# A change to a kernel

A Trainium2 kernel in Tile for eight cores. Each change is traced through the code before it is run; then its result is given, and at the end why.

## The inputs

From the reference program:

~~~python
D_MODEL = 1024
BATCH = 1
SEQ = 1024
DEPTH = 2
GROUP_WIDTH = D_MODEL // 2
D_MIX = 3 * GROUP_WIDTH
BLOCK = 128
RMS_EPS = 1e-6
NEG_INF = -1e30
MLA_HEADS = 8
MLA_NOPE_DIM = 64
MLA_ROPE_DIM = 32
MLA_QK_DIM = MLA_NOPE_DIM + MLA_ROPE_DIM
MLA_V_DIM = 64
MLA_Q_LORA = 256
MLA_KV_LORA = 128
ROPE_THETA = 10000.0
CONV_DIM = GROUP_WIDTH
CONV_WIDTH = 3
SWA_HEADS = 8
SWA_KV_HEADS = 2
SWA_GROUP = SWA_HEADS // SWA_KV_HEADS
SWA_HEAD_DIM = 64
SWA_WINDOW = 128
IN_SPLITS = (
    MLA_Q_LORA, MLA_KV_LORA, MLA_ROPE_DIM, GROUP_WIDTH,
    CONV_DIM, CONV_DIM, CONV_DIM, GROUP_WIDTH,
    SWA_HEADS * SWA_HEAD_DIM, SWA_KV_HEADS * SWA_HEAD_DIM,
    SWA_KV_HEADS * SWA_HEAD_DIM, GROUP_WIDTH,
)
IN_COLS = sum(IN_SPLITS)
kernel_name = "hymba_mla_shortconv_swa_hybrid"
_drawn_inputs = setup_float32
def setup_float32(seed: int = 0) -> dict:
    key = jax.random.key(0)
    ks = jax.random.split(key, 14)
    f32 = jnp.float32
    def nrm(k, shape, scale):
        return jax.random.normal(k, shape, f32) * scale
    def gain(k, n):
        return 1.0 + 0.02 * jax.random.normal(k, (DEPTH, n), f32)
    return {
        "x": jax.random.normal(ks[0], (BATCH, SEQ, D_MODEL), f32),
        "norm_g": gain(ks[1], D_MODEL),
        "w_in": nrm(ks[2], (DEPTH, D_MODEL, IN_COLS), D_MODEL ** -0.5),
        "mla_q_a_norm": gain(ks[3], MLA_Q_LORA),
        "mla_w_qb": nrm(ks[4], (DEPTH, MLA_Q_LORA, MLA_HEADS * MLA_QK_DIM), MLA_Q_LORA ** -0.5),
        "mla_kv_a_norm": gain(ks[5], MLA_KV_LORA),
        "mla_w_kvb": nrm(ks[6], (DEPTH, MLA_KV_LORA, MLA_HEADS * (MLA_NOPE_DIM + MLA_V_DIM)), MLA_KV_LORA ** -0.5),
        "mla_q_norm": gain(ks[7], MLA_QK_DIM),
        "mla_k_norm": gain(ks[8], MLA_QK_DIM),
        "conv_w": nrm(ks[9], (DEPTH, CONV_WIDTH, CONV_DIM), CONV_WIDTH ** -0.5),
        "swa_q_norm": gain(ks[10], SWA_HEAD_DIM),
        "swa_k_norm": gain(ks[11], SWA_HEAD_DIM),
        "swa_sinks": nrm(ks[12], (DEPTH, SWA_HEADS), 0.5),
        "w_out": nrm(ks[13], (DEPTH, D_MIX, D_MODEL), D_MIX ** -0.5),
    }
def setup_float32(seed=0):
    import zlib
    import numpy as np
    out = dict(_drawn_inputs(seed))
    spreads = {}
    factors = {'norm_g': 2.693,
     'mla_q_a_norm': 8.0,
     'mla_kv_a_norm': 8.0,
     'mla_q_norm': 8.0,
     'mla_k_norm': 8.0,
     'swa_q_norm': 8.0,
     'swa_k_norm': 8.0,
     'swa_sinks': 200.0}
    for name, (base, spread) in spreads.items():
        noise = np.random.default_rng([zlib.crc32(name.encode()), seed]).standard_normal(out[name].shape)
        drawn = base * np.exp(spread * noise) if base else spread * noise
        out[name] = __import__('jax').numpy.asarray(drawn.astype(out[name].dtype))
    for name, factor in factors.items():
        out[name] = (out[name] * factor).astype(out[name].dtype)
    return out
def setup_inputs():
    return {k: jnp.asarray(v).astype(jnp.bfloat16) for k, v in setup_float32(0).items()}
~~~

## The kernel

This version passes the check below. Parts that the changes do not touch are left out, as marked.

~~~python
import numpy as np
import ml_dtypes
import concourse.bass as bass
import concourse.tile as tile
from concourse import mybir
from concourse.libnrt import PhysicalAddress, get_dma_mask_from_physical, logical_to_physical_core_id
from concourse.kernels.custom_comms.operand import DstId, remote_transfer
A = mybir.AluOpType
F = mybir.ActivationFunctionType
BF = mybir.dt.bfloat16
H = mybir.dt.float16
F32 = mybir.dt.float32
X = mybir.AxisListType.X
POOL = mybir.EngineType.Pool
GROUPS = [list(range(8))]
EPS = 1e-6
# ... lines 17 to 20 left out
def _tables():
# ... lines 22 to 26 left out
    blk = np.zeros((128, 128), np.float32)
# ... lines 28 to 45 left out
    flag = np.repeat((np.arange(8) >= 2).astype(np.float32), 128)[:, None]
    t["rope"] = np.concatenate([co, co, -si, si, flag], axis=1).astype(np.float32)
# ... lines 48 to 50 left out
def kernel(tc, ins, outs):
# ... lines 52 to 59 left out
    vpid = nc.vector.partition_id()
    from contextlib import ExitStack
    with ExitStack() as es:
        cp = es.enter_context(tc.sbuf_pool(name="const", bufs=1))
        wp = es.enter_context(tc.sbuf_pool(name="w", bufs=1))
        ap_ = es.enter_context(tc.sbuf_pool(name="act", bufs=1))
        sp = es.enter_context(tc.sbuf_pool(name="small", bufs=2))
# ... lines 67 to 73 stand in the diff
        nc.scalar.dma_start(out=gx[:, 0, :], in_=ins["norm_g"][0:1, :].to_broadcast([128, 1024]))
        S_ = K()
        S_.ga = cp.tile([128, 6], BF, name="ga")
        nc.scalar.dma_start(out=S_.ga[:, 0:4], in_=ins["mla_q_a_norm"].rearrange("l (c p) -> p (l c)", p=128))
        nc.scalar.dma_start(out=S_.ga[:, 4:6], in_=ins["mla_kv_a_norm"].rearrange("l p -> p l"))
        c128 = cp.tile([128, 4, 128], BF, name="c128")
        nc.scalar.dma_start(out=c128[:].rearrange("p a b -> p (a b)"), in_=D["c128"][:, :])
        ident, blk, maskq, maskt = (c128[:, i, :] for i in range(4))
        maskw = cp.tile([128, 512], BF, name="maskw")
        nc.vector.memset(maskw[:, 0:384], 0.0)
        nc.vector.tensor_copy(out=maskw[:, 384:512], in_=maskq)
        ident16 = cp.tile([128, 128], H, name="ident16")
        nc.vector.tensor_copy(out=ident16[:], in_=ident)
        epst = cp.tile([128, 1], F32, name="epst")
        nc.vector.memset(epst[:], EPS)
        onec = cp.tile([128, 1], BF, name="onec")
        nc.vector.memset(onec[:], 1.0)
        rope = cp.tile([128, 65], F32, name="rope")
        flag = rope[:, 64:65]
        bias = [cp.tile([128, 4, 256], BF, name=f"bias{b}") for b in range(2)]
        W = [K(), K()]
        prev_dma = []
        def wload(out, in_, eng=None):
            d = (eng or nc.sync).dma_start(out=out, in_=in_)
            if len(prev_dma) >= 4:
                tc.add_manual_dep(d.ins, prev_dma[-4].ins.name,
                                  mybir.DependencyInfo(mybir.DependencyClass.Sync, mybir.DependencyReason.DATA),
                                  reason="pace")
            prev_dma.append(d)
            return d
        def load_weights(l, part):
            w = W[l]
            win = w_in[l].rearrange("(k p) n -> p k n", p=128)
            if part == 0:
                w.lat = wp.tile([128, 8, 416], BF, name=f"wlat{l}")
                w.qb = wp.tile([128, 2, 768], BF, name=f"wqb{l}")
# ... lines 110 to 114 left out
            elif part == 1:
                w.sq = wp.tile([128, 8, 256], BF, name=f"wsq{l}", tag="wsq")
                w.skv = wp.tile([128, 8, 2, 64], BF, name=f"wskv{l}", tag="wskv")
# ... lines 118 to 224 left out
        def prep_diag(l):
            w = W[l]
            w.dg = cp.tile([128, 2, 3, 128], H, name=f"dg{l}")
            for m in range(2):
                for j in range(3):
                    nc.gpsimd.tensor_scalar(out=w.dg[:, m, j, :], in0=ident16[:], scalar1=w.cwf[:, m, j:j + 1],
                                            scalar2=None, op0=A.mult)
# ... lines 232 to 244 left out
        def rsqrt(out_, in_, scale, bias_ap):
            t = sp.tile(list(in_.shape), F32, name="rs_t", tag=f"rs{in_.shape[-1]}")
            nc.scalar.activation(out=t[:], in_=in_, func=F.Ln, bias=bias_ap, scale=scale)
            nc.scalar.activation(out=out_, in_=t[:], func=F.Exp, scale=-0.5)
        def arms():
            for arm in tc.SwitchCoreId([POOL], n=512):
                me = arm.logical % 8
# ... lines 252 to 260 left out
        def pair_send(name, dst, dst_slot, src_of):
            with tc.collective(replica_groups=GROUPS, shared_outs=[dst[:]], sems=1, stream="pair",
                               alternate_barrier_sems=True) as cc:
                for me, target, arm in arms():
                    tr = []
                    for d in range(2):
# ... lines 267 to 269 left out
                        tr.append(remote_transfer(dst_ids=[DstId(rid=pa.rid, pnc=pa.pnc)], dma_engine_mask=mask,
                                                  remote_sem=cc.sems[0].sem, src=src_of(d), dst=dst_slot(me & 1)))
                    cc.remote_dma_fused(tr)
                cc.wait_inc(cc.sems[0], 16, acquire=[dst[:]], expected_ns=2500)
        def one_send(dst, src, to, stream, wide=False):
            with tc.collective(replica_groups=GROUPS, shared_outs=[dst[:]], sems=1, stream=stream,
                               alternate_barrier_sems=True) as cc:
                for me, target, arm in arms():
                    pa, mask = target(to(me))
                    assert not wide or mask.bit_count() == 16
                    cc.remote_dma_fused([remote_transfer(
                        dst_ids=[DstId(rid=pa.rid, pnc=pa.pnc)], dma_engine_mask=mask if wide else low8(mask),
                        remote_sem=cc.sems[0].sem, src=src[:], dst=dst[:])])
                cc.wait_inc(cc.sems[0], 16 if wide else 8, acquire=[dst[:]], expected_ns=2500)
        def chip(dst, src, **pat):
            with tc.collective(replica_groups=GROUPS, shared_outs=[dst[:]], sems=1, stream="chip",
                               alternate_barrier_sems=True) as cc:
                n = cc.remote_dma_broadcast_einops(dst[:], src[:], remote_sem=cc.sems[0], **pat)
                cc.wait_inc(cc.sems[0], n, acquire=[dst[:]])
        qkv_s = ap_.tile([128, 8, 258], H, name="qkv_s")
        nc.vector.memset(qkv_s[:, :, 256:258], 1.0)
        kTm = ap_.tile([128, 1024], H, name="kTm")
        nc.vector.memset(kTm[96:97, :], 1.0)
        tpar = nc.tensor.partition_id() % 2
        E_ = mybir.EngineType
        es.enter_context(tc.manual_schedule(engines={E_.PE, E_.Activation, E_.DVE, E_.Pool}))
        def gate_a(ps, shape):
            xc = ap_.tile(shape, H, name="gxc", tag="gxc", bufs=3)
            nc.vector.tensor_scalar(out=xc[:], in0=ps, scalar1=-40.0, scalar2=None, op0=A.max)
            return xc
        def gate_b(xc, shape):
            t = ap_.tile(shape, F32, name="gt", tag="gt", bufs=1)
            nc.scalar.activation(out=t[:], in_=xc[:], func=F.Exp, scale=-1.0)
            nc.scalar.activation(out=t[:], in_=t[:], func=F.Ln, bias=1.0)
            s = ap_.tile(shape, H, name="gs16", tag="gs16", bufs=2)
            nc.scalar.activation(out=s[:], in_=t[:], func=F.Exp, scale=-1.0)
            return s
        def gate_c(xc, s, shape, name):
            g = ap_.tile(shape, H, name=name, tag=name)
            nc.vector.tensor_tensor(out=g[:], in0=xc[:], in1=s[:], op=A.mult)
            return g
        warm = cp.tile([128, 512], H, name="warm")
        nc.vector.memset(warm[:], 0.0)
        def heat(n):
            pw = psF([128, 512])
            for _ in range(n):
                nc.tensor.matmul(pw[:], lhsT=warm[:, 0:128], rhs=warm[:], start=True, stop=True)
        heat(8)
        x_cur = x_bf
        for l in range(2):
            w = W[l]
            ss = sp.tile([128, 3], F32, name="ss")
            if l == 0:
# ... lines 323 to 336 stand in the diff
            hown = ap_.tile([128, 8, 128], H, name="hown", tag="hown")
            for n in range(2):
                pt = psF([128, 4, 128], H)
                for k in range(4):
                    nc.tensor.transpose(pt[:, k, :], hr[n][:, k * 128:(k + 1) * 128], ident16[:])
                if n == 0:
                    nc.vector.tensor_copy(out=hown[:, 0:4], in_=pt[:])
                else:
                    nc.scalar.copy(out=hown[:, 4:8], in_=pt[:])
            h2 = ap_.tile([128, 2, 8, 128], H, name="h2", tag="h2")
            pair_send("h", h2, lambda s: h2[:, s], lambda d: hown[:])
# ... lines 348 to 350 left out
            else:
                xg = wp.tile([128, 8, 1024], BF, name="xg", tag="wo", bufs=2)
            pl = psF([128, 3, 128])
            pm = psF([128, 64])
# ... lines 355 to 363 left out
            lsq = ap_.tile([128, 3, 128], BF, name="lsq", tag="lsq")
            nc.scalar.activation(out=lsq[:], in_=pl[:], func=F.Square)
            lat = ap_.tile([128, 3, 128], H, name="lat", tag="lat")
            for m in (2, 0, 1):
                nc.vector.tensor_scalar(out=lat[:, m, :], in0=pl[:, m, :], scalar1=w.glf[:, m:m + 1], scalar2=None,
                                        op0=A.mult)
            def gm_mm(a, b):
# ... lines 371 to 377 stand in the diff
            nc.tensor.matmul(pm[:, 33:34], lhsT=lsq[:, 2, :], rhs=onec[:], start=True, stop=True)
            nc.tensor.matmul(pm[:, 32:33], lhsT=lsq[:, 0, :], rhs=onec[:], start=True, stop=False)
            nc.tensor.matmul(pm[:, 32:33], lhsT=lsq[:, 1, :], rhs=onec[:], start=False, stop=True)
            pkvs = [psF([128, 4, 128]) for n in range(2)]
            for n in range(2):
                nc.tensor.matmul(pkvs[n][:], lhsT=lat[:, 2, :], rhs=w.kvb[:, n * 512:(n + 1) * 512],
                                 start=True, stop=True)
            pqs = []
            for n in range(2):
                pq = psF([128, 4, 96])
                for m in range(2):
                    nc.tensor.matmul(pq[:], lhsT=lat[:, m, :], rhs=w.qb[:, m, n * 384:(n + 1) * 384],
                                     start=(m == 0), stop=(m == 1))
                pqs.append(pq)
            if l == 1:
                gm_mm(3, 8)
            else:
                heat(5)
            mkr = sp.tile([128, 34], F32, name="mkr")
            nc.vector.tensor_copy(out=mkr[:], in_=pm[:, 0:34])
            eq = sp.tile([128, 1], F32, name="eq")
            nc.vector.tensor_scalar(out=eq[:], in0=mkr[:, 32:33], scalar1=EPS / 256, scalar2=EPS * EPS, op0=A.mult,
                                    op1=A.add)
            rkv = sp.tile([128, 1], F32, name="rkv")
            rsqrt(rkv[:], mkr[:, 33:34], 1.0 / 128, epst[:])
# ... lines 403 to 411 left out
            for n in range(2):
                nc.scalar.activation(out=qkv_s[:, 4 * n:4 * n + 4, 192:256], in_=pkvs[n][:, :, 64:128], func=F.Copy,
                                     scale=rkv[:])
# ... lines 415 to 436 left out
            rsqrt(rk[:], st[:, 8:16], 1.0 / 96, ek[:])
            qrope(1)
            nc.vector.tensor_reduce(out=st[:, 0:8], in_=sqq[:], axis=X, op=A.add)
            rq = sp.tile([128, 8], F32, name="rq")
            rsqrt(rq[:], st[:, 0:8], 1.0 / 96, eq[:])
            rkk = sp.tile([128, 8], F32, name="rkk")
            nc.vector.tensor_scalar(out=rkk[:], in0=rk[:], scalar1=rkv[:], scalar2=None, op0=A.mult)
            for n in range(2):
                hs = slice(4 * n, 4 * n + 4)
                nc.vector.tensor_tensor(out=qkv_s[:, hs, 96:160], in0=pkvs[n][:, :, 0:64],
                                        in1=rkk[:, hs].unsqueeze(2).to_broadcast([128, 4, 64]), op=A.mult)
            nc.vector.tensor_tensor(out=qkv_s[:, :, 160:192], in0=kt[:].unsqueeze(1).to_broadcast([128, 8, 32]),
                                    in1=rk[:].unsqueeze(2).to_broadcast([128, 8, 32]), op=A.mult)
            nc.vector.tensor_tensor(out=q1[:], in0=q1[:], in1=q2[:], op=A.add)
            for n in range(2):
                hs = slice(4 * n, 4 * n + 4)
                nc.vector.tensor_tensor(out=qkv_s[:, hs, 0:64], in0=pqs[n][:, :, 0:64],
                                        in1=rq[:, hs].unsqueeze(2).to_broadcast([128, 4, 64]), op=A.mult)
            nc.vector.tensor_tensor(out=qkv_s[:, :, 64:96], in0=q1[:],
                                    in1=rq[:].unsqueeze(2).to_broadcast([128, 8, 32]), op=A.mult)
            qkv = ap_.tile([128, 8, 258], H, name="qkv", tag="qkv")
            chip(qkv, qkv_s, rearrange="R p S f -> S p R f")
            def proj_mm(pc, wt, ms=(0, 1)):
                for m in ms:
                    for k in range(8):
# ... lines 462 to 481 stand in the diff
                                                   in1=bias[b][:, hh, :], scale=-1.0, scalar=w.nsink[:, hh:hh + 1],
                                                   op0=A.add, op1=A.min, accum_out=nms[:, hh:hh + 1])
                tmp = sp.tile([128, 4], F32, name="tmps")
                nc.vector.tensor_tensor(out=tmp[:], in0=nms[:], in1=w.nsink, op=A.subtract)
                SW[b] = (sb, nms, tmp)
            def swaexp(b):
                sb, nms, tmp = SW[b]
                ls = sp.tile([128, 4], F32, name="ls")
                p = ap_.tile([128, 4, 256], H, name="pswa", tag="pswa")
                for hh in range(4):
                    nc.scalar.activation(out=p[:, hh, :], in_=sb[:, hh, :], func=F.Exp, scale=-1.0,
                                         bias=nms[:, hh:hh + 1], accum_out=ls[:, hh:hh + 1])
                es_ = sp.tile([128, 4], F32, name="es_")
                nc.scalar.activation(out=es_[:], in_=tmp[:], func=F.Exp)
                SW[b] = (p, ls, es_)
# ... lines 497 to 508 stand in the diff
                pTs_ = ap_.tile([128, 8, 128], H, name="pTs_", tag="pTs_")
                for g in range(2):
                    pt = psF([128, 4, 128])
                    for i in range(4 * g, 4 * g + 4):
                        nc.tensor.matmul(pt[:, i % 4, :], lhsT=p[:, i // 2, (i % 2) * 128:(i % 2) * 128 + 128],
                                         rhs=dl[:, i // 2, :], start=True, stop=True)
                    if g == 0:
                        nc.vector.tensor_copy(out=pTs_[:, 0:4], in_=pt[:])
                    else:
                        nc.scalar.copy(out=pTs_[:, 4:8], in_=pt[:])
                SW[b] = pTs_
            def swa3(b):
                pTs_ = SW[b]
                po = psF([128, 2, 128])
                for hi in range(2):
                    for m in range(2):
                        for kb in range(2):
                            nc.tensor.matmul(po[64 * hi:64 * hi + 64, m, :], lhsT=vS[:, b + kb, :],
                                             rhs=pTs_[:, 2 * (2 * hi + m) + kb, :], start=(kb == 0), stop=(kb == 1))
                SW[b] = po
            def swa4(b):
                po = SW[b]
                nc.vector.tensor_tensor(out=yos[:, b], in0=po[:], in1=gsw[:, :, b * 128:(b + 1) * 128],
# ... lines 532 to 567 stand in the diff
            rsqrt(rsq_[:].rearrange("p a b -> p (a b)"), pmq[:].rearrange("p a b -> p (a b)"), 1.0, epst[:])
# ... lines 569 to 574 stand in the diff
            ptq = psF([128, 1024], H)
            ptk = psF([128, 1024], H)
            def tr(dst, c0, b0):
                for b in range(b0, b0 + 4):
                    nc.tensor.transpose(dst[0:96, b * 128:(b + 1) * 128], qkv[:, b, c0:c0 + 96], ident16[:])
            def ev(dst, src, hf, g):
                cs = slice(hf * 512, (hf + 1) * 512)
# ... lines 582 to 633 stand in the diff
                    nc.tensor.matmul(pn[0:1, i * 128:(i + 1) * 128], lhsT=nms_[t][:, i:i + 1], rhs=ident16[:],
                                     start=True, stop=True)
                nc.scalar.copy(out=qT[96:97, t * 256:(t + 1) * 256], in_=pn[0:1, 0:256])
            pTs = {}
            def sexp(t):
                for jp in range(t + 1):
                    ps = psF([128, 512])
                    last = jp == t
                    for u in range(2):
                        j = 2 * jp + u
                        kk_ = kTm[0:97, j * 128:(j + 1) * 128]
                        if not last:
                            nc.tensor.matmul(ps[:, u * 256:u * 256 + 256], lhsT=kk_, rhs=qT[0:97, t * 256:t * 256 + 256],
                                             start=True, stop=True)
                        else:
                            q0 = j * 128
                            nc.tensor.matmul(ps[:, u * 256:u * 256 + 128], lhsT=ident, rhs=maskt, start=True,
                                             stop=False)
                            nc.tensor.matmul(ps[:, u * 256:u * 256 + 128], lhsT=kk_, rhs=qT[0:97, q0:q0 + 128],
                                             start=False, stop=True)
                            if u == 0:
                                nc.tensor.matmul(ps[:, 128:256], lhsT=kk_, rhs=qT[0:97, q0 + 128:q0 + 256],
                                                 start=True, stop=True)
                    n = 384 if last else 512
                    pT = ap_.tile([128, 512], H, name="pT", tag="pT", bufs=8)
                    nc.scalar.activation(out=pT[:, 0:n], in_=ps[:, 0:n], func=F.Exp)
                    pTs[t, jp] = pT
            def pv_mm(t):
                po = psF([128, 2, 66])
                for i in range(2):
                    qb = 2 * t + i
                    for j in range(qb + 1):
                        c0 = 256 if j == 2 * t + 1 else (j % 2) * 256 + i * 128
                        nc.tensor.matmul(po[:, i, :], lhsT=pTs[t, j // 2][:, c0:c0 + 128], rhs=qkv[:, j, 192:258],
                                         start=(j == 0), stop=(j == qb))
                rl = sp.tile([128, 2, 1], F32, name="rl")
# ... lines 670 to 717 stand in the diff
            py = psF([128, 2, 256])
            for m in range(2):
# ... lines 720 to 777 stand in the diff
                        for me, target, arm in arms():
                            pa, mask = target(0)
                            cc.remote_dma_fused([remote_transfer(
                                dst_ids=[DstId(rid=pa.rid, pnc=pa.pnc)], dma_engine_mask=mask,
                                remote_sem=cc.sems[n].sem, src=x_new[:, a:b], dst=xg[:, me, a:b])])
                            if me == 0:
                                tot = 0
# ... lines 785 to 788 left out
                with tc.If(pid == 0):
                    for a, b in cuts:
                        nc.sync.dma_start(out=out[:, a:b].rearrange("(r p) d -> p r d", p=128), in_=xg[:, :, a:b])
            x_cur = x_new
~~~

## The check

Each version is built for the chip and then run in the instruction-level simulator with its race detector on. The run must end, and the outputs must be finite and agree with the reference within bounds. A version can fail by a data race, a semaphore race, a deadlock, NaN or inf, wrong values, a read of memory that it has not written, or a refusal by the build. The simulator fills memory that was never written with NaN and refuses most reads of bytes that still belong to an earlier tile. Tile gives a tile its slot at its first write; tiles of one tag take their slots in the order in which the code first writes them, while other ready work may be reordered; a deadlock over slots is found when the kernel is built.

## Change 1, to the kernel above

~~~diff
--- before.py
+++ after.py
@@ -67,7 +67,9 @@
         pp = es.enter_context(tc.psum_pool(name="ps", bufs=1))
         nc.scalar.preload_act_table_set("natural_log_exp_and_others")
         def psF(shape, dt=F32):
-            return pp.tile(shape, dt, name="psF", tag="F", bufs=8)
+            return pp.tile(shape, dt, name="psF", tag="F", bufs=6)
+        def psG(shape, dt=F32):
+            return pp.tile(shape, dt, name="psG", tag="G", bufs=2)
         x_bf = ap_.tile([128, 1024], BF, name="x_bf")
         nc.sync.dma_start(out=x_bf[:], in_=x_in)
         gx = cp.tile([128, 2, 1024], BF, name="gx")
@@ -323,14 +325,20 @@
                 xgf = ap_.tile([128, 1024], F32, name="xgf", tag="xgf")
             for i, (a, b) in enumerate(((0, 512), (512, 768), (768, 1024))):
                 junk = ap_.tile([128, 512], BF, name="junk", tag="junk")
-                nc.scalar.activation(out=junk[:, 0:b - a], in_=x_cur[:, a:b], func=F.Square, accum_out=ss[:, i:i + 1])
-            for n in range(2):
-                sl = slice(n * 512, (n + 1) * 512)
-                nc.vector.tensor_tensor(out=xgf[:, sl], in0=x_cur[:, sl], in1=gx[:, l, sl], op=A.mult)
+                nc.scalar.activation(out=junk[:, 0:b - a], in_=x_cur[:, a:b], func=F.Square, scale=1.0 / 32,
+                                     accum_out=ss[:, i:i + 1])
             sst = sp.tile([128, 1], F32, name="sst")
-            nc.vector.tensor_reduce(out=sst[:], in_=ss[:], axis=X, op=A.add)
+            def xg_mul(a, b):
+                nc.vector.tensor_tensor(out=xgf[:, a:b], in0=x_cur[:, a:b], in1=gx[:, l, a:b], op=A.mult)
+            if l == 0:
+                xg_mul(0, 512)
+                xg_mul(512, 768)
+            nc.vector.tensor_scalar(out=sst[:], in0=ss[:, 0:1], scalar1=ss[:, 1:2], scalar2=EPS, op0=A.add, op1=A.add)
+            if l == 1:
+                xg_mul(512, 768)
+            xg_mul(768, 1024)
             r = sp.tile([128, 1], F32, name="r")
-            rsqrt(r[:], sst[:], 1.0 / 1024, epst[:])
+            rsqrt(r[:], ss[:, 2:3], 1.0, sst[:])
             hr = [ap_.tile([128, 512], H, name=f"hr{n}", tag=f"hr{n}") for n in range(2)]
             nc.vector.tensor_scalar(out=hr[0][:], in0=xgf[:, 0:512], scalar1=r[:], scalar2=None, op0=A.mult)
             nc.scalar.activation(out=hr[1][:], in_=xgf[:, 512:1024], func=F.Copy, scale=r[:])
@@ -371,7 +379,7 @@
                 for k in range(a, b):
                     nc.tensor.matmul(pg[:], lhsT=hown[:, k, :], rhs=w.gm[:, k, :], start=(k == 0), stop=(k == 7))
             if l == 1:
-                pg = psF([128, 512])
+                pg = psG([128, 512])
                 gm_mm(0, 3)
             else:
                 heat(2)
@@ -462,20 +470,23 @@
                         nc.tensor.matmul(pc[:, m], lhsT=wt[:, k, m * 128:(m + 1) * 128], rhs=h2[:, :, k, :],
                                          start=(k == 0), stop=(k == 7))
             def ptile():
-                return psF([128, 2, 2, 128])
+                return psG([128, 2, 2, 128])
             def fl(pc):
                 return pc[:].rearrange("p m b c -> p m (b c)")
             yoc = ap_.tile([128, 2, 2, 128], BF, name="yoc", tag="yoc")
             yos = ap_.tile([128, 2, 2, 128], H, name="yos", tag="yos")
             SW = {}
-            def swa1(b):
-                nms = sp.tile([128, 4], F32, name="nms")
+            def swa1_pe(b):
                 pss = [psF([128, 2, 256]) for i in range(2)]
                 for m in range(2):
                     for i in range(2):
                         lo = 64 * i
                         nc.tensor.matmul(pss[i][:, m, :], lhsT=qT2[lo:lo + 64, m, b, :],
                                          rhs=kT[lo:lo + 64, b * 128:b * 128 + 256], start=True, stop=True)
+                SW[b] = pss
+            def swa1_dv(b):
+                pss = SW[b]
+                nms = sp.tile([128, 4], F32, name="nms")
                 sb = ap_.tile([128, 4, 256], F32, name="sb", tag="sb")
                 for hh in (0, 2, 1, 3):
                     nc.vector.tensor_tensor_reduce(out=sb[:, hh, :], in0=pss[hh // 2][:, hh % 2, :],
@@ -497,12 +508,12 @@
             def swa1b(b):
                 p, ls, es_ = SW[b]
                 nc.vector.tensor_tensor(out=ls[:], in0=ls[:], in1=es_[:], op=A.add)
-                rls = sp.tile([128, 4], F32, name="rls")
-                nc.vector.reciprocal(out=rls[:], in_=ls[:])
+                rls = sp.tile([128, 4], H, name="rls")
+                with nc.allow_low_precision(reason="scales an fp16 identity"):
+                    nc.vector.reciprocal(out=rls[:], in_=ls[:])
                 dl = ap_.tile([128, 4, 128], H, name="dl", tag="dl")
-                for s in range(4):
-                    nc.vector.tensor_scalar(out=dl[:, s, :], in0=ident16[:], scalar1=rls[:, s:s + 1], scalar2=None,
-                                            op0=A.mult)
+                nc.vector.tensor_tensor(out=dl[:], in0=ident16[:].unsqueeze(1).to_broadcast([128, 4, 128]),
+                                        in1=rls[:].unsqueeze(2).to_broadcast([128, 4, 128]), op=A.mult)
                 SW[b] = (p, dl)
             def swa2(b):
                 p, dl = SW[b]
@@ -532,36 +543,40 @@
                                         op=A.mult)
             if l == 0:
                 prep_small2()
-            pk = psF([128, 512])
-            for k in range(8):
-                nc.tensor.matmul(pk[0:64, 0:256].rearrange("p (a b) -> p a b", a=2), lhsT=w.skv[:, k, 0, :],
-                                 rhs=h2[:, :, k, :], start=(k == 0), stop=(k == 7))
-            ssk = ap_.tile([64, 256], BF, name="ssk", tag="ssk")
-            nc.scalar.activation(out=ssk[:], in_=pk[0:64, 0:256], func=F.Square)
-            pv = psF([128, 2, 64])
+            pkv = psF([128, 2, 2, 64])
             for b in range(2):
                 for k in range(8):
-                    nc.tensor.matmul(pv[:, b, :], lhsT=h2[:, b, k, :], rhs=w.skv[:, k, 1, :], start=(k == 0),
-                                     stop=(k == 7))
-            nc.tensor.matmul(pk[0:64, 256:512], lhsT=blk[0:64, 0:64], rhs=ssk[:], start=True, stop=True)
-            ha = ap_.tile([128, 196], H, name="ha", tag="ha")
+                    nc.tensor.matmul(pkv[:, b], lhsT=h2[:, b, k, :], rhs=w.skv[:, k], start=(k == 0), stop=(k == 7))
+            ssk = sp.tile([128, 2], F32, name="ssk")
+            for b in range(2):
+                jk = ap_.tile([128, 64], BF, name="jk", tag="jk")
+                nc.scalar.activation(out=jk[:], in_=pkv[:, b, 0, :], func=F.Square, scale=0.125,
+                                     accum_out=ssk[:, b:b + 1])
             vS = ap_.tile([128, 3, 64], H, name="vS", tag="vS")
-            nc.scalar.copy(out=vS[:, 1:3, :], in_=pv[:])
-            nc.scalar.copy(out=ha[:, 128:192], in_=pv[:, 1, :])
-            rsk = ap_.tile([64, 256], F32, name="rsk", tag="rsk")
-            rsqrt(rsk[:], pk[0:64, 256:512], 1.0, epst[0:64, :])
-            kT = ap_.tile([128, 384], H, name="kT", tag="kT")
-            for hf in range(2):
-                nc.vector.tensor_tensor(out=kT[64 * hf:64 * hf + 64, 128:384], in0=pk[0:64, 0:256], in1=rsk[:],
-                                        op=A.mult)
-            nc.vector.tensor_copy(out=ha[:, 0:128], in_=kT[:, 256:384])
+            nc.scalar.copy(out=vS[:, 1:3, :], in_=pkv[:, :, 1, :])
+            rsk = sp.tile([128, 2], F32, name="rsk")
+            rsqrt(rsk[:], ssk[:], 1.0, epst[:])
+            krow = ap_.tile([128, 2, 2, 64], H, name="krow", tag="krow")
+            for b in range(2):
+                nc.scalar.activation(out=krow[:, b], in_=pkv[:, b, 0:1, :].to_broadcast([128, 2, 64]), func=F.Copy,
+                                     scale=rsk[:, b:b + 1])
+            if l == 1:
+                gmx = gate_a(pg[:], [128, 512])
             psq = ptile()
             proj_mm(psq, w.sq)
             ssq = ap_.tile([128, 2, 256], BF, name="ssq", tag="ssq")
             nc.scalar.activation(out=ssq[:], in_=fl(psq), func=F.Square)
             U = ap_.tile([128, 2, 260], H, name="U", tag="U")
             pc2 = ptile()
-            proj_mm(pc2, w.c[:, :, 2, :])
+            proj_mm(pc2, w.c[:, :, 2, :], (0,))
+            ptkk = psF([128, 2, 128], H)
+            for b in range(2):
+                nc.tensor.transpose(ptkk[:, b, :], krow[:, b].rearrange("p a b -> p (a b)"), ident16[:])
+            kT = ap_.tile([128, 384], H, name="kT", tag="kT")
+            nc.vector.tensor_copy(out=kT[:, 128:384], in_=ptkk[:].rearrange("p a b -> p (a b)"))
+            ha = ap_.tile([128, 196], H, name="ha", tag="ha")
+            nc.gpsimd.tensor_copy(out=ha[:, 128:192], in_=vS[:, 2, :])
+            nc.gpsimd.tensor_copy(out=ha[:, 0:128], in_=kT[:, 256:384])
             pmq = psF([128, 2, 256])
             nc.tensor.matmul(pmq[:], lhsT=blk, rhs=ssq[:], start=True, stop=True)
             rsq_ = ap_.tile([128, 2, 256], F32, name="rsq_", tag="rsq_")
@@ -569,6 +584,7 @@
             qT2 = ap_.tile([128, 2, 2, 128], H, name="qT2", tag="qT2")
             nc.vector.scalar_tensor_tensor(out=qT2[:].rearrange("p a b c -> p a (b c)"), in0=fl(psq), scalar=w.gsw,
                                            in1=rsq_[:], op0=A.mult, op1=A.mult)
+            proj_mm(pc2, w.c[:, :, 2, :], (1,))
             csb = ap_.tile([128, 2, 256], H, name="csb", tag="csb")
             nc.scalar.copy(out=csb[:], in_=fl(pc2))
             qT = ap_.tile([128, 1024], H, name="qT", tag="qT")
@@ -582,52 +598,41 @@
                 if g == "q":
                     nc.vector.tensor_scalar(out=dst[0:96, cs], in0=src[0:96, cs], scalar1=w.gcol, scalar2=None,
                                             op0=A.mult)
-                elif hf:
-                    nc.vector.tensor_copy(out=dst[0:96, cs], in_=src[0:96, cs])
                 else:
                     nc.scalar.copy(out=dst[0:96, cs], in_=src[0:96, cs])
-            tr(ptk, 96, 0)
-            tr(ptk, 96, 4)
-            tr(ptq, 0, 4)
-            tr(ptq, 0, 0)
-            ev(kTm, ptk, 0, "k")
-            ev(kTm, ptk, 1, "k")
-            ev(qT, ptq, 1, "q")
-            ev(qT, ptq, 0, "q")
-            pc0 = ptile()
-            proj_mm(pc0, w.c[:, :, 0, :])
-            nc.vector.tensor_tensor(out=U[:, :, 2:258], in0=fl(pc0), in1=csb[:], op=A.mult)
-            nc.vector.tensor_copy(out=ha[:, 192:196].rearrange("p (a b) -> p a b", a=2), in_=U[:, :, 256:258])
-            hl = ap_.tile([128, 196], H, name="hl", tag="hl")
-            one_send(hl, ha, lambda me: (me + 2) % 8, "pair")
-            prep_diag(l)
-            if l == 1:
-                gmx = gate_a(pg[:], [128, 512])
             o_s = ap_.tile([128, 8, 64], H, name="o_s", tag="o_s")
             nms_ = {}
-            def smax(t):
+            def smax_pe(t):
                 two = t >= 2
-                nm = sp.tile([128, 2], F32, name="nm", bufs=4)
-                nm2 = sp.tile([128, 2], F32, name="nm2") if two else None
-                for i in range(2):
-                    qb = 2 * t + i
-                    d0 = qb * 128
-                    for kh in range(1 + two):
+                pss = {}
+                for kh in range(1 + two):
+                    for i in range(2):
+                        d0 = (2 * t + i) * 128
                         a = kh * 512
                         n = min(d0 + 128, a + 512) - a
-                        ps = psF([128, 512])
-                        nc.tensor.matmul(ps[:, 0:n], lhsT=qT[0:96, d0:d0 + 128], rhs=kTm[0:96, a:a + n],
+                        pss[kh, i] = psF([128, 512])
+                        nc.tensor.matmul(pss[kh, i][:, 0:n], lhsT=qT[0:96, d0:d0 + 128], rhs=kTm[0:96, a:a + n],
                                          start=True, stop=True)
+                nms_[t] = pss
+            def smax_dv(t):
+                two = t >= 2
+                pss = nms_[t]
+                nm = sp.tile([128, 2], H, name="nm", bufs=4)
+                nm2 = sp.tile([128, 2], F32, name="nm2") if two else None
+                for kh in range(1 + two):
+                    for i in range(2):
+                        n = min((2 * t + i) * 128 + 128, kh * 512 + 512) - kh * 512
+                        ps = pss[kh, i]
                         if kh < two:
                             nc.vector.tensor_reduce(out=nm2[:, i:i + 1], in_=ps[:, 0:n], axis=X, op=A.max, negate=True)
                         else:
                             sj = ap_.tile([128, 512], BF, name="sj", tag="sj")
-                            nc.vector.tensor_tensor_reduce(
-                                out=sj[:, 0:n], in0=ps[:, 0:n], in1=maskw[:, 512 - n:512], scale=-1.0,
-                                scalar=nm2[:, i:i + 1] if two else 3e38, op0=A.add, op1=A.min, accum_out=nm[:, i:i + 1])
-                nmh = sp.tile([128, 2], H, name="nmh", bufs=4)
-                nc.vector.tensor_copy(out=nmh[:], in_=nm[:])
-                nms_[t] = nmh
+                            with nc.allow_low_precision(reason="a maximum, rounded once"):
+                                nc.vector.tensor_tensor_reduce(
+                                    out=sj[:, 0:n], in0=ps[:, 0:n], in1=maskw[:, 512 - n:512], scale=-1.0,
+                                    scalar=nm2[:, i:i + 1] if two else 65504.0, op0=A.add, op1=A.min,
+                                    accum_out=nm[:, i:i + 1])
+                nms_[t] = nm
             def aug(t):
                 pn = psF([128, 512])
                 for i in range(2):
@@ -670,48 +675,70 @@
                 nc.vector.reciprocal(out=rl[:], in_=po[:, :, 64:65])
                 nc.vector.tensor_tensor(out=o_s[:, 2 * t:2 * t + 2, :], in0=po[:, :, 0:64],
                                         in1=rl[:].to_broadcast([128, 2, 64]), op=A.mult)
+            for h_ in range(2):
+                tr(ptk, 96, 4 * h_)
+            for h_ in (1, 0):
+                tr(ptq, 0, 4 * h_)
+            ev(kTm, ptk, 0, "k")
+            ev(kTm, ptk, 1, "k")
+            ev(qT, ptq, 1, "q")
+            ev(qT, ptq, 0, "q")
+            swa1_pe(1)
+            pc0 = ptile()
+            proj_mm(pc0, w.c[:, :, 0, :], (0,))
+            swa1_dv(1)
+            smax_pe(3)
+            proj_mm(pc0, w.c[:, :, 0, :], (1,))
+            smax_dv(3)
+            swaexp(1)
+            nc.vector.tensor_tensor(out=U[:, :, 2:258], in0=fl(pc0), in1=csb[:], op=A.mult)
+            nc.gpsimd.tensor_copy(out=ha[:, 192:196].rearrange("p (a b) -> p a b", a=2), in_=U[:, :, 256:258])
+            hl = ap_.tile([128, 196], H, name="hl", tag="hl")
+            one_send(hl, ha, lambda me: (me + 2) % 8, "pair")
+            prep_diag(l)
+            smax_pe(2)
+            pc3 = ptile()
+            proj_mm(pc3, w.c[:, :, 3, :], (0,))
+            aug(3)
+            smax_dv(2)
+            swa1b(1)
+            sexp(3)
+            smax_pe(1)
+            proj_mm(pc3, w.c[:, :, 3, :], (1,))
+            smax_dv(1)
+            aug(2)
+            sexp(2)
+            cgx = gate_a(fl(pc3), [128, 2, 256])
+            smax_pe(0)
+            swa2(1)
+            smax_dv(0)
+            pv_mm(3)
+            aug(1)
+            nc.gpsimd.tensor_copy(out=kT[:, 0:128], in_=hl[:, 0:128])
+            nc.gpsimd.tensor_copy(out=vS[:, 0, :], in_=hl[:, 128:192])
+            nc.gpsimd.tensor_scalar(out=U[:, :, 0:2], in0=hl[:, 192:196].rearrange("p (a b) -> p a b", a=2),
+                                    scalar1=flag, scalar2=None, op0=A.mult)
             psg = ptile()
-            pc3 = ptile()
-            smax(3)
-            swa1(1)
-            smax(2)
-            aug(3)
-            proj_mm(pc3, w.c[:, :, 3, :], (0,))
-            sexp(3)
-            smax(1)
-            aug(2)
-            proj_mm(pc3, w.c[:, :, 3, :], (1,))
-            swaexp(1)
-            sexp(2)
-            swa1b(1)
-            cgx = gate_a(fl(pc3), [128, 2, 256])
-            smax(0)
-            aug(1)
             proj_mm(psg, w.sg, (0,))
-            pv_mm(3)
             sexp(1)
-            swa2(1)
-            nc.vector.tensor_copy(out=kT[:, 0:128], in_=hl[:, 0:128])
-            nc.vector.tensor_copy(out=vS[:, 0, :], in_=hl[:, 128:192])
-            nc.vector.tensor_scalar(out=U[:, :, 0:2], in0=hl[:, 192:196].rearrange("p (a b) -> p a b", a=2),
-                                    scalar1=flag, scalar2=None, op0=A.mult)
-            swa1(0)
             aug(0)
+            swa1_pe(0)
+            pv_mm(2)
+            swa1_dv(0)
+            sexp(0)
             proj_mm(psg, w.sg, (1,))
-            pv_mm(2)
-            sexp(0)
-            swaexp(0)
             cgs = gate_b(cgx, [128, 2, 256])
             pv_mm(1)
-            swa3(1)
-            sgx = gate_a(fl(psg), [128, 2, 256])
+            swaexp(0)
             pv_mm(0)
             o_r = ap_.tile([128, 8, 64], H, name="o_r", tag="o_r")
             chip(o_r, o_s, rearrange="R p S f -> S p R f")
-            swa1b(0)
+            swa3(1)
+            sgx = gate_a(fl(psg), [128, 2, 256])
+            sgc = gate_c(cgx, cgs, [128, 2, 256], "sgc")
             pc1 = ptile()
             proj_mm(pc1, w.c[:, :, 1, :])
-            sgc = gate_c(cgx, cgs, [128, 2, 256], "sgc")
+            swa1b(0)
             sgs = gate_b(sgx, [128, 2, 256])
             gb = ap_.tile([128, 2, 256], H, name="gb", tag="gb")
             nc.vector.tensor_tensor(out=gb[:], in0=fl(pc1), in1=sgc[:], op=A.mult)
@@ -720,58 +747,65 @@
                 for j in range(3):
                     nc.tensor.matmul(py[:, m, :], lhsT=w.dg[:, m, j, :], rhs=U[:, m, j:j + 256], start=(j == 0),
                                      stop=(j == 2))
-            if l == 0:
-                pg = psF([128, 512])
-                gm_mm(0, 8)
-                gmx = gate_a(pg[:], [128, 512])
             swa2(0)
             for m in range(2):
                 nc.vector.tensor_tensor(out=yoc[:, :, m, :], in0=py[:, m, :].rearrange("p (b c) -> p b c", b=2),
                                         in1=gb[:, m, :].rearrange("p (b c) -> p b c", b=2), op=A.mult)
+            if l == 0:
+                pg = psG([128, 512])
+                gm_mm(0, 8)
+                gmx = gate_a(pg[:], [128, 512])
             gsw = gate_c(sgx, sgs, [128, 2, 256], "gswa")
             swa4(1)
+            prt = ap_.tile([128, 1024], H, name="prt", tag="prt")
+            oth = ap_.tile([128, 1024], H, name="oth", tag="oth")
+            pps = [psG([128, 512]) for n in range(2)]
+            def g_mm(ps, who, cols, cs, last):
+                for c in cs:
+                    nc.tensor.matmul(ps, lhsT=(yoc, yos)[c // 2][:, bass.ds(who, 1), c % 2, :].rearrange("p a b -> p (a b)"),
+                                     rhs=w.o[:, c, cols], start=(c == 0), stop=(c == last))
+            for n in range(2):
+                g_mm(pps[n][:], 1 - tpar, slice(n * 512, (n + 1) * 512), (0, 1), 3)
             swa3(0)
+            cuts = ((0, 512), (512, 768), (768, 1024)) if l == 0 else ((0, 256), (256, 640), (640, 1024))
+            pos = [psF([128, 512]) for _ in cuts]
+            g_mm(pos[0][:, 0:cuts[0][1]], tpar, slice(0, cuts[0][1]), (0, 1), 9)
             swa4(0)
+            for n in range(2):
+                g_mm(pps[n][:], 1 - tpar, slice(n * 512, (n + 1) * 512), (2, 3), 3)
+            nc.scalar.copy(out=oth[:, 0:512], in_=pps[0][:])
+            nc.vector.tensor_copy(out=oth[:, 512:1024], in_=pps[1][:])
             gms = gate_b(gmx, [128, 512])
             gm = gate_c(gmx, gms, [128, 512], "gm")
             ym = ap_.tile([128, 512], H, name="ym", tag="ym")
             nc.vector.tensor_tensor(out=ym[:], in0=o_r[:].rearrange("p a b -> p (a b)"), in1=gm[:], op=A.mult)
-            prt = ap_.tile([128, 1024], H, name="prt", tag="prt")
-            oth = ap_.tile([128, 1024], H, name="oth", tag="oth")
-            pps = [psF([128, 512]) for n in range(2)]
-            def g_mm(ps, who, n, cs):
-                sl = slice(n * 512, (n + 1) * 512)
-                for c in cs:
-                    nc.tensor.matmul(ps[n][:], lhsT=(yoc, yos)[c // 2][:, bass.ds(who, 1), c % 2, :].rearrange("p a b -> p (a b)"),
-                                     rhs=w.o[:, c, sl], start=(c == 0), stop=(c == 3))
-            for cs in ((0, 1), (2, 3)):
-                for n in range(2):
-                    g_mm(pps, 1 - tpar, n, cs)
-            for n in range(2):
-                sl = slice(n * 512, (n + 1) * 512)
-                nc.scalar.copy(out=oth[:, sl], in_=pps[n][:])
             one_send(prt, oth, lambda me: me ^ 1, "pair", wide=True)
+            g_mm(pos[0][:, 0:cuts[0][1]], tpar, slice(0, cuts[0][1]), (2, 3), 9)
             pt = psF([128, 4, 128], H)
             for i in range(4):
                 nc.tensor.transpose(pt[:, i, :], ym[:, i * 128:(i + 1) * 128], ident16[:])
             ymT = ap_.tile([128, 4, 128], H, name="ymT", tag="ymT")
             nc.vector.tensor_copy(out=ymT[:], in_=pt[:])
+            for (a, b), ps in list(zip(cuts, pos))[1:]:
+                g_mm(ps[:, 0:b - a], tpar, slice(a, b), (0, 1, 2, 3), 9)
             xr = ap_.tile([128, 1024], F32, name="xr", tag="xr")
-            for n in range(2):
-                sl = slice(n * 512, (n + 1) * 512)
-                nc.vector.tensor_tensor(out=xr[:, sl], in0=x_cur[:, sl], in1=prt[:, sl], op=A.add)
-            x_new = ap_.tile([128, 1024], F32 if l == 0 else BF, name=f"x_new{l}", tag="x_new")
+            x_new = ap_.tile([128, 1024], F32 if l == 0 else BF, name=f"x_new{l}", tag=f"x_new{l}")
             if l == 0:
                 xgf = ap_.tile([128, 1024], F32, name="xgf", tag="xgf")
-            for (a, b) in ((0, 512), (512, 768), (768, 1024)) if l == 0 else ((0, 256), (256, 640), (640, 1024)):
-                po_ = psF([128, 512])
-                for c in range(8):
-                    lhs = ((yoc, yos)[c // 2][:, bass.ds(tpar, 1), c % 2, :].rearrange("p a b -> p (a b)") if c < 4
-                           else ymT[:, c - 4, :])
-                    nc.tensor.matmul(po_[:, 0:b - a], lhsT=lhs, rhs=w.o[:, c, a:b], start=(c == 0), stop=(c == 7))
-                nc.vector.tensor_tensor(out=x_new[:, a:b], in0=po_[:, 0:b - a], in1=xr[:, a:b], op=A.add)
+            def vadd(o, i0, i1):
+                nc.vector.tensor_tensor(out=o, in0=i0, in1=i1, op=A.add)
+            for i, ((a, b), ps) in enumerate(zip(cuts, pos)):
+                for c in range(4):
+                    nc.tensor.matmul(ps[:, 0:b - a], lhsT=ymT[:, c, :], rhs=w.o[:, 4 + c, a:b], start=False, stop=(c == 3))
+                if i < 2:
+                    vadd(xr[:, a:b], ps[:, 0:b - a], x_cur[:, a:b])
+                    vadd(x_new[:, a:b], xr[:, a:b], prt[:, a:b])
+                else:
+                    vadd(xr[:, a:b], x_cur[:, a:b], prt[:, a:b])
+                    if l == 0:
+                        nc.vector.tensor_tensor(out=xgf[:, 0:512], in0=x_new[:, 0:512], in1=gx[:, 1, 0:512], op=A.mult)
+                    vadd(x_new[:, a:b], ps[:, 0:b - a], xr[:, a:b])
             if l == 1:
-                cuts = ((0, 256), (256, 640), (640, 1024))
                 with tc.collective(replica_groups=GROUPS, shared_outs=[xg[:]], sems=3, stream="fin",
                                    alternate_barrier_sems=True) as cc:
                     for n, (a, b) in enumerate(cuts):
~~~

### Trace

1. Hunks in order.
   - PSUM tag F drops from 8 to 6 buffers, and tag G is new with 2.
   - RMS head: Square gains `scale=1.0 / 32`, `sst` becomes a bias, `xg_mul` writes `xgf` in pieces.
   - `pg` and `ptile` move to tag G.
   - `swa1` splits into `swa1_pe` and `swa1_dv`; `rls` becomes fp16 and `dl` one op.
   - SWA keys and values share `pkv`; `ssk` and `rsk` change shape and pool; `jk`, `krow`, `ptkk` are new; `ha` is written on Pool; `gmx` of layer 1 moves; `pc2` is split.
   - `smax` splits, with `nm` in fp16 and no `nmh`. The attention calls are reordered, and the `hl` reads go to Pool.
   - Tail: `pps` in G, `pos` opened early, `x_new` per-layer tag, `xgf[:, 0:512]` computed in layer 0's tail.

2. PSUM space. Each tile here is at most 2 KiB per partition: `[128, 512]` F32, `[128, 1024]` H and `[128, 2, 2, 128]` F32 are each exactly one bank. Six plus two is eight banks, which the Trainium skill gives as the whole of PSUM. It fits.

3. Can six F slots deadlock at the head? PE, ACT, DVE and Pool are under `manual_schedule`, so the test is how many tiles lie between first write and last access in code order. `pl` and `pm` make 2, and `heat(2)`, after the last read of `pl`, makes 2 again with `pm`. `pl` is last read by `lat` in the printed lines. Then `pm`, two `pkvs` and two `pqs` make 5, and `heat(5)` in layer 0 makes exactly 6. `mkr` then drops `pm`, and the `qkv_s` writes drop the other four. Lines 355 to 363, 403 to 411 and 415 to 436 are left out; nothing printed puts a seventh there.

4. F through attention. `pkv` is dropped by `krow`, `ptkk` by `kT`, and `pmq` by its rsqrt. `ptq` and `ptk` are 2, dropped by the four `ev` calls. `swa1_pe(1)` holds 2 until `swa1_dv(1)`. `smax_pe(3)` holds 4 until `smax_dv(3)`. `smax_pe(2)` holds 4 while `aug(3)` adds `pn`, so 5. `sexp` holds one at a time. `smax_pe(0)` holds 2 and `swa2(1)` adds one, so 3. `swa1_pe(0)` plus `pv_mm(2)` is 3. No count passes 6.

5. F in the tail. `po` of `swa3(1)` stays until `swa4(1)`; with `py` and the `pt` of `swa2(0)` that is 3. Then `po` of `swa3(0)` and `pos[0]` are 2; later `pos[0]` and `pt`, then the three `pos`, stay under 6. Closed.

6. G slots. In layer 1 `pg` is first written by `gm_mm(0, 3)` and last read by `gmx = gate_a(pg[:], [128, 512])`, which precedes `psq`. `psq` and `pc2` are 2; `qT2` drops `psq` and `csb` drops `pc2`. `pc0` ends at `U`, before `pc3`; `pc3` ends at `cgx`, before `psg`; `psg` ends at `sgx`, before `pc1`; `pc1` ends at `gb`. Layer 0's `pg` ends at its `gmx`, before the two `pps`. The maximum is 2.

7. SBUF rings of one or few buffers.
   - `pT` has 8: `sexp(3)` takes 4 and `sexp(2)` 3, then `pv_mm(3)` frees 4 before `sexp(1)` takes 2.
   - `pswa`, `dl`, `pTs_`, `sb`: block 1's readers `swaexp(1)`, `swa2(1)`, `swa3(1)` stand before block 0's writers `swa1_dv(0)`, `swaexp(0)`, `swa1b(0)`, `swa2(0)`.
   - `gxc` has 3 and each layer uses 3, all consumed by `gate_c` before the next layer. `gs16` holds at most `cgs` and `sgs`, then `gms`.
   - `x_new`: layer 1 now reads `x_cur` after the first write of its own `x_new`. With one shared slot that would be circular, but `tag=f"x_new{l}"` separates them.
   The new tag costs 2 KiB; `ssk` and `rsk` are smaller.

8. RMS head. Squares of `x/32` sum to mean pieces. `sst` is piece 0 plus piece 1 plus EPS, and Ln takes `ss[:, 2:3] + sst`, so the mean plus EPS. `xgf[:, 0:512]` in layer 1: who writes it? The tail does, `in1=gx[:, 1, 0:512]`, in the turn for cut 2 of layer 0, after `x_new[:, 0:512]` was written for cut 0. Layer 1 writes 512:768 and 768:1024 itself, and does not rebind `xgf`, since that is under `if l == 0`. No load of `gx` can lie between the tail and the old read in layer 1, since the lines between are printed. All 1024 columns are covered.

9. SWA keys. `pkv[:, b]` takes `lhsT=h2[:, b, k, :]` and `rhs=w.skv[:, k]`, giving 128 tokens by (key 64, value 64). The two groups in one bank run one after the other: b=1's first matmul clears bits only after b=0 is complete. Square with 0.125 gives 1/64 per term, a mean over 64, as a head mean requires. `krow` repeats the key twice; the transpose gives rows 0:64 and 64:128 alike, as `kT[lo:lo + 64]` needs. Output dtype H equals the input, with even unit-step runs of 128, which suits the Trainium skill's rule on 2-byte transposes in PSUM. The printed old code applied no gain to keys either; none is lost.

10. Is every part of `ha`, `vS`, `U`, `kT` written before its read? `ha` gets 0:128, 128:192 and 192:196 on Pool before `one_send`. `swa1_pe(1)` reads `kT[:, 128:384]`, written by the copy of `ptkk`. `swa1_pe(0)` reads 0:256, after Pool's copy from `hl`. `vS[:, 0]` is read first by `swa3(0)`. `U[:, :, 0:2]` is written before `py`, which reads up to column 257. All Pool operands are SBUF, so its lack of PSUM access is no obstacle. Pool waits for `hl` only after issuing its own send, so the neighbours cannot block each other there.

11. fp16 statistics. `nm` holds the negated row maximum, previously rounded to fp16 in `nmh`; the same value now rounds at the accumulator. Gains of about 8 on q and k keep it in the hundreds or low thousands, below 65504, and the start value 65504 is itself fp16. `aug(t)` reads `nms_[t]` only after `smax_dv(t)` replaced the dict of PSUM tiles: 3, 2, 1, 0 each in that order. `ls` includes the sink and its largest term is near 1, so `rls` lies roughly between 1/257 and 1; fp16 holds it. Both narrow outputs stand under `allow_low_precision`, so the builder's precision check is addressed.

12. Accumulation in the tail. `pos[0]` starts at c=0 of (0, 1), continues with (2, 3), and ends with the `ymT` terms with `start=False`. Other tiles between occupy other banks, so no `first_mm` clears its bits. `pps` 0 and 1 are separate banks. `pc2`, `pc0`, `pc3` and `psg` finish the m=0 group before starting m=1. The sums hold.

13. Residual. Cuts 0 and 1 give (ps + `x_cur`) + `prt`, and cut 2 gives ps + (`x_cur` + `prt`); each vector op has at most one PSUM tensor. `oth` has both halves written before `one_send`. `prt` is read after its acquire.

14. No fault survives. The riskiest new access is the sixth F slot, taken by `heat(5)` in layer 0; it closes because `lat` has read `pl` before `pkvs` is written. What remains open is in lines left out and in the builder's view of the fp16 accumulator. The forecast is a pass.

Verdict before the run: it passes the check (chance of passing: 84 in 100).

### Result

The version passed the check.

## Why change 1 passed

A near version deadlocked:

~~~text
concourse.bass_interp.DeadlockException: Deadlock detected!
Tile x_new1_4842 (needed by I-4848, InstTensorTensor from kernel.py::788) is waiting for a slot of tag 'x_new' of pool 'act' (bufs=1); all of that tag's slots are held by x_new0_2564.
If the tiles on a line above must be live at the same time, raise bufs= for their tag or give some of them another tag.
Core 0, ins I-4853, InstTensorTensor from kernel.py::788 deadlocked waiting for instruction I-4848, InstTensorTensor from kernel.py::788 to start in instruction I-4853
[cut]
~~~

From that version to this one (the hunks that bear on the fault; 3 others are left out):

~~~diff
--- before.py
+++ after.py
@@ -782,5 +790,5 @@
                 g_mm(ps[:, 0:b - a], tpar, slice(a, b), (0, 1, 2, 3), 9)
             xr = ap_.tile([128, 1024], F32, name="xr", tag="xr")
-            x_new = ap_.tile([128, 1024], F32 if l == 0 else BF, name=f"x_new{l}", tag="x_new")
+            x_new = ap_.tile([128, 1024], F32 if l == 0 else BF, name=f"x_new{l}", tag=f"x_new{l}")
             if l == 0:
                 xgf = ap_.tile([128, 1024], F32, name="xgf", tag="xgf")
~~~

The likeliest break was the residual tail of layer 1, where `x_cur` is layer 0's `x_new`. For cut 0, `vadd(x_new[:, a:b], xr[:, a:b], prt[:, a:b])` first writes the new tile. For cuts 1 and 2, `vadd(xr[:, a:b], ps[:, 0:b - a], x_cur[:, a:b])` and `vadd(xr[:, a:b], x_cur[:, a:b], prt[:, a:b])` still read the old one. All are DVE instructions, and `tc.manual_schedule` names DVE.

With one slot, the new tile waits for those reads, which stand behind its own first write. The near version has `tag="x_new"`. Its message says `x_new1_4842`, needed by I-4848, waits for tag 'x_new' (bufs=1), held by `x_new0_2564`; I-4853, from the same source line, waits for I-4848. By the hunk's numbering, line 788 is the body of `vadd`. The message does not print the operands of I-4853, but its number fits: after I-4848 come the four `ymT` matmuls of cut 1, and then `vadd(xr[:, a:b], ps[:, 0:b - a], x_cur[:, a:b])`, the first reader of the old tile that stands behind the new tile's first write.

`tag=f"x_new{l}"` gives each layer its own slot and breaks the cycle. The kernel before the change could share the tag because its `xr` loop read all of `x_cur` before `x_new` was first written. That a tile takes its slot at its first write comes from the check's statement; that the old tile still held the slot comes from the message.

On a chip. No chip run of this version is shown, and a pass in the simulator leaves that open.

The trace in hindsight. The forecast was right. Step 7 decided it: "With one shared slot that would be circular" is what the near version's message reports. Recounted: `smax_pe(3)` and later `smax_pe(2)` each hold 2 × 2 = 4 F tiles, `aug(3)` beside the second four makes 5, and at the head `heat(5)` makes 6; `pT` reaches 4 + 3 = 7 of 8; the new slot is 1024 × 2 bytes = 2 KiB. Step 14 ranked the F slot riskiest, but the run that broke did so at `x_new`. Step 3 rested on left-out lines, and the score size in step 11 was an estimate. The pass settles for the build and simulator the left-out lines, and with them the F slots, and the fp16 accumulator: the doubts step 14 left open.

To carry over. When a residual sum is split into per-cut writes of a new tile, check whether later cuts still read the old tile under the same one-buffer tag on an in-order engine; if they do, the tiles need separate slots.
